# A change to a kernel

A Trainium2 kernel in raw Bass. Each change is traced through the code before it is run; then its result is given, and at the end why.

## The inputs

From the reference program:

~~~python
D_MODEL = 2048
BATCH = 1
SEQ = 1024
DEPTH = 2
CHUNK = 64
Q_BLOCK = 128
N_A_LAYERS = DEPTH // 2
N_B_LAYERS = DEPTH - N_A_LAYERS
MLA_HEADS = 16
MLA_NOPE = 128
MLA_ROPE = 64
MLA_V = 128
Q_RANK = 512
KV_RANK = 512
MLA_WIDTH = MLA_HEADS * MLA_V
MLA_IN = Q_RANK + KV_RANK + MLA_ROPE + MLA_WIDTH
ROPE_THETA = 10000.0
SW_HEADS = 32
SW_KV_HEADS = 4
SW_HEAD_DIM = 64
SW_WIDTH = SW_HEADS * SW_HEAD_DIM
WINDOW = 128
WIN_CHUNKS = WINDOW // CHUNK
ALIBI_MAX_EXP = 8.0
EPS = 1e-6
NEG = -1e30
kernel_name = "yoco_mla_swa_sink_hybrid"
_drawn_inputs = setup_inputs
def setup_inputs(seed: int = 0) -> dict:
    key = jax.random.key(seed)
    ks = jax.random.split(key, 24)
    f32 = jnp.float32
    def w(k, shape, fan_in):
        return jax.random.normal(k, shape, f32) * (fan_in ** -0.5)
    def gain(k, shape):
        return 1.0 + 0.02 * jax.random.normal(k, shape, f32)
    nA, nB = N_A_LAYERS, N_B_LAYERS
    return {
        "x": jax.random.normal(ks[0], (BATCH, SEQ, D_MODEL), f32),
        "a_norm_g": gain(ks[1], (nA, D_MODEL)),
        "a_w_in": w(ks[2], (nA, D_MODEL, MLA_IN), D_MODEL),
        "a_q_norm_g": gain(ks[3], (nA, Q_RANK)),
        "a_w_uq": w(ks[4], (nA, Q_RANK, MLA_HEADS * (MLA_NOPE + MLA_ROPE)), Q_RANK),
        "a_kv_norm_g": gain(ks[5], (nA, KV_RANK)),
        "a_w_ukv": w(ks[6], (nA, KV_RANK, MLA_HEADS * (MLA_NOPE + MLA_V)), KV_RANK),
        "a_qn_g": gain(ks[7], (nA, MLA_NOPE)),
        "a_qr_g": gain(ks[8], (nA, MLA_ROPE)),
        "a_kn_g": gain(ks[9], (nA, MLA_NOPE)),
        "a_kr_g": gain(ks[10], (nA, MLA_ROPE)),
        "a_w_o": w(ks[11], (nA, MLA_WIDTH, D_MODEL), MLA_WIDTH),
        "kv_norm_g": gain(ks[12], (D_MODEL,)),
        "w_kv": w(ks[13], (D_MODEL, 2 * SW_KV_HEADS * SW_HEAD_DIM), D_MODEL),
        "k_norm_g": gain(ks[14], (SW_HEAD_DIM,)),
        "b_norm_g": gain(ks[15], (nB, D_MODEL)),
        "b_w_in": w(ks[16], (nB, D_MODEL, 2 * SW_WIDTH), D_MODEL),
        "b_q_norm_g": gain(ks[17], (nB, SW_HEAD_DIM)),
        "b_sinks": 0.5 * jax.random.normal(ks[18], (nB, SW_HEADS), f32),
        "b_w_o": w(ks[19], (nB, SW_WIDTH, D_MODEL), SW_WIDTH),
    }
def setup_inputs(seed=0):
    import zlib
    import numpy as np
    out = dict(_drawn_inputs(seed))
    spreads = {}
    factors = {'a_norm_g': 8.0,
     'a_q_norm_g': 8.0,
     'a_kv_norm_g': 8.0,
     'a_qn_g': 8.0,
     'a_qr_g': 8.0,
     'a_kn_g': 8.0,
     'a_kr_g': 8.0,
     'kv_norm_g': 8.0,
     'k_norm_g': 8.0,
     'b_norm_g': 8.0,
     'b_q_norm_g': 8.0,
     'b_sinks': 5.718}
    for name, (base, spread) in spreads.items():
        noise = np.random.default_rng([zlib.crc32(name.encode()), seed]).standard_normal(out[name].shape)
        drawn = base * np.exp(spread * noise) if base else spread * noise
        out[name] = __import__('jax').numpy.asarray(drawn.astype(out[name].dtype))
    for name, factor in factors.items():
        out[name] = (out[name] * factor).astype(out[name].dtype)
    return out
~~~

## The kernel

This version passes the check below. Parts that the changes do not touch are left out, as marked.

~~~python
from contextlib import ExitStack
import concourse.bass as bass
from concourse import mybir
F32 = mybir.dt.float32
F32R = mybir.dt.float32r
ALU = mybir.AluOpType
ACT = mybir.ActivationFunctionType
AX = mybir.AxisListType
P = 128
D = 2048
TOK = 1024
NT = TOK // P
BANK = 512
# ... lines 14 to 16 left out
HEADS, NOPE, ROPE, VDIM = 16, 128, 64, 128
QW = NOPE + ROPE
KVW = NOPE + VDIM
GATE_COL = 2 * RANK + ROPE
SCALE_A = float(QW) ** -0.5
SWH, SWKV, SWD, CHUNK = 32, 4, 64, 64
# ... lines 23 to 28 left out
SUB = BANK // P
# ... lines 30 to 34 left out
    first = 0
    for n, run in enumerate(runs):
        count = run["count"]
# ... lines 38 to 40 left out
        after = (runs[n + 1], 0, first + count) if n + 1 < len(runs) else None
# ... lines 42 to 53 left out
    runs = ()
# ... lines 55 to 57 left out
        kt, runs = self.KT, self.runs
# ... lines 59 to 246 left out
        self.summed = sem(f"{name}_summed")
# ... lines 248 to 278 left out
        self.sums = sb("sums", [P, sums])
        self.squared = sem("squared")
        self.summed = sem("summed")
# ... lines 282 to 293 left out
        for _source, squares, _target, sums, _factors in sets:
            nc.vector.tensor_reduce(sums, squares, AX.X, ALU.add).then_inc(self.summed, 1)
        for n, (source, _squares, _target, sums, _factors) in enumerate(sets):
# ... lines 297 to 304 left out
def spread(x, width):
    return x.unsqueeze(len(x.shape)).to_broadcast([*x.shape, width])
# ... lines 307 to 313 left out
        self.products = sem("products")
# ... lines 315 to 319 left out
        nc, half = self.nc, ROPE // 2
# ... lines 321 to 331 left out
        nc, half = self.nc, ROPE // 2
# ... lines 333 to 351 left out
        self.runs = [
            dict(kind="c", width=BANK, count=1, weight=part(0, BANK), gain=gain, swap=True, waits_left=True),
            dict(kind="c", width=BANK, count=1, weight=part(RANK, BANK), gain=gain, swap=True),
            dict(kind="k_r", width=ROPE, count=1, weight=part(2 * RANK, ROPE), gain=gain),
            dict(kind="gate", width=BANK, count=D // BANK, weight=part(GATE_COL, BANK), gain=gain),
        ]
# ... lines 358 to 471 left out
        both = lambda x: x[:, :].rearrange("p (n t) -> p n t", n=2)
# ... lines 473 to 502 left out
        self.runs = [run("q", 0, 1, waits_left=True, **q), run("q", 1, self.PAIRS - 1, **q),
                     run("kv", 0, 1, waits_left=True, **kv), run("kv", 1, self.PAIRS - 1, **kv)]
# ... lines 505 to 524 left out
        half = 2 * NT
# ... lines 526 to 529 left out
        found = []
# ... lines 531 to 547 left out
        kind = run["kind"]
        act.wait_ge(self.out_stored, j * 32 + 16)
        columns = slice(0, QW if kind == "q" else NOPE)
# ... lines 551 to 561 left out
        kind = run["kind"]
# ... lines 563 to 589 left out
        self.runs = [run(0, 1, waits_left=True), run(1, D // BANK - 1)]
# ... lines 591 to 650 left out
        self.runs = [run("kv", io["w_kv"], 0, 1, keep["kv_norm_gain"], waits_left=True),
                     run("q", io["b_w_in"], 0, D // BANK, keep["b_norm_gain"]),
                     run("gate", io["b_w_in"], D, D // BANK, keep["b_norm_gain"])]
# ... lines 654 to 679 left out
        io, kind = self.io, run["kind"]
# ... lines 681 to 685 left out
        half = BANK // 2
# ... lines 687 to 695 left out
class LatentAttention:
    PREPS = 6
    def __init__(self, io, keep):
        self.io, self.keep = io, keep
    def build(self, nc):
        io, keep = self.io, self.keep
        with ExitStack() as ctx:
            sb = lambda n, s, d=F32: ctx.enter_context(nc.sbuf_tensor(f"mla_{n}", s, d))
            ps = lambda n, s: ctx.enter_context(nc.psum_tensor(f"mla_{n}", s, F32))
# ... lines 705 to 718 left out
            neg_max = sb("neg_max", [P, NT])
# ... lines 720 to 726 left out
            og_t = sb("og_t", [P, TOK])
# ... lines 728 to 730 left out
            turn = ps("turn", [P, BANK])
            edge_made = sem("edge_made")
            gain_made = sem("gain_made")
            raw_loaded, gate_loaded = ([sem(f"{n}{b}") for b in range(2)] for n in ("raw_loaded", "gate_loaded"))
# ... lines 735 to 737 left out
            turn_free = sem("turn_free")
# ... lines 739 to 746 left out
            summed = sem("summed")
            inverted = sem("inverted")
            second_taken = sem("second_taken")
            o_taken = sem("o_taken")
            gated = sem("gated")
# ... lines 752 to 776 left out
            def step(h, b, t, lag):
                if t >= lag:
                    return None if known(h, HEADS) else (h, b, t - lag)
                return None if known(h, 0) else (h - 1, 1 - b, NT + t - lag)
# ... lines 781 to 816 left out
            def _(pe):
# ... lines 818 to 822 left out
                def prepare(h, b, u):
                    if u == 0:
                        pe.wait_ge(raw_loaded[b], (h - b) * 24 + 48)
                    tiles = range(u % 2 * SUB, u % 2 * SUB + SUB)
                    raw = kv_raw[b] if u >= 4 else q_raw[b]
                    first = NOPE if u in (2, 3) else 0
                    turn_four(prep_use(h, u), [raw[:, t, first:first + P] for t in tiles])
# ... lines 830 to 848 left out
                def turn_probs(h, t):
                    pe.wait_ge(exped, h * NT + (t + 3))
                    for n in range(2 if wide(t) else 1):
                        pe.wait_ge(p_free[n], h * NT + (t + 1) if n == 0 else h * SUB + (t - SUB + 1))
                        for m in range(n * SUB, min(n * SUB + SUB, t + 1)):
                            last = nc.tensor.transpose(turned[n][:, (m - n * SUB) * P:(m - n * SUB + 1) * P],
                                                       probs[t % 4][:, m * P:(m + 1) * P], ident[:, :])
                        last.then_inc(p_full[n], 1)
# ... lines 857 to 871 left out
                def turn_output(h, b, half):
                    pe.wait_ge(gated, h * NT + (half * SUB + SUB + 2))
                    turn_four(output_use(h, half), [og[b][:, t, :] for t in range(half * SUB, half * SUB + SUB)])
# ... lines 875 to 893 left out
                def body(h, b):
                    for t in range(NT):
                        slot(h, b, t)
                def after(h, b):
                    for t in range(3):
                        slot(h, b, t)
# ... lines 900 to 903 left out
            def _(act):
# ... lines 905 to 907 left out
                def prepare(h, b, u):
                    cols = slice(u % 2 * BANK, u % 2 * BANK + BANK)
                    to, scale = ((qn_hi[b], q_gain_scaled[:, :]), (qr[b], 1.0), (kn_hi[b], k_gain[:, :]))[u // 2]
                    split_hi(prep_use(h, u), prep_hi(h, u), to[:, cols], scale)
                def exp(h, t):
                    act.wait_ge(maxed, h * NT + (t + 1))
                    w = (t + 1) * P
                    nc.scalar.activation(probs[t % 4][:, 0:w], scores[t % 2][:, 0:w], ACT.Exp,
                                         bias=neg_max[:, t:t + 1], accum_out=row_sum[:, t:t + 1]).then_inc(exped, 1)
                def split_probs(h, t):
                    act.wait_ge(summed, h * NT + (t + 1))
                    for n in range(2 if wide(t) else 1):
                        tiles = slice(n * SUB, min(n * SUB + SUB, t + 1))
                        act.wait_ge(p_full[n], h * NT + (t + 1) if n == 0 else h * SUB + (t - SUB + 1))
                        w = (tiles.stop - tiles.start) * P
                        nc.scalar.activation(pt_hi[t % 2][:, tiles, :].rearrange("p a c -> p (a c)"),
                                             turned[n][:, 0:w], ACT.Copy).then_inc(p_hi[n], 1)
                def take_second(h, t):
                    act.wait_ge(summed, h * NT + (t + 3))
                    act.wait_ge(inverted, h * NT + (t + 1))
                    nc.scalar.activation(second[t % 2][:, :], out[:, VDIM:2 * VDIM], ACT.Copy,
                                         scale=inverse[:, t:t + 1]).then_inc(second_taken, 1)
# ... lines 930 to 934 left out
                def slot(h, b, t):
                    if step(h, b, t, 2):
                        at, _, tile = step(h, b, t, 2)
# ... lines 938 to 940 left out
                    if step(h, b, t, 3):
                        at, _, tile = step(h, b, t, 3)
# ... lines 943 to 945 left out
                def body(h, b):
                    for t in range(NT):
                        slot(h, b, t)
                def after(h, b):
                    for t in range(3):
                        slot(h, b, t)
                head_loop(act, body, after)
            @block.vector
            def _(dve):
# ... lines 955 to 961 left out
                def prepare(h, b, u):
                    cols = slice(u % 2 * BANK, u % 2 * BANK + BANK)
                    if u in (2, 3):
                        low = qr[b][ROPE:P, cols]
                        split_lo(prep_hi(h, u), low, low.bitcast(F32), None, rows=slice(ROPE, P))
                    else:
                        hi, lo, scale = (qn_hi[b], qn_lo[b], q_gain_scaled) if u < 2 else (kn_hi[b], kn_lo[b], k_gain)
                        split_lo(prep_hi(h, u), lo[:, cols], hi[:, cols].bitcast(F32), scale[:, :])
                def find_max(h, t):
                    dve.wait_ge(scored, h * NT + (t + 1))
                    nc.vector.tensor_reduce(neg_max[:, t:t + 1], scores[t % 2][:, 0:(t + 1) * P], AX.X, ALU.max,
                                            negate=True).then_inc(maxed, 1)
                def split_probs(h, t):
                    dve.wait_ge(exped, h * NT + (t + 3))
                    nc.vector.reciprocal(inverse[:, t:t + 1], row_sum[:, t:t + 1]).then_inc(inverted, 1)
                    for n in range(2 if wide(t) else 1):
# ... lines 978 to 980 left out
                        flat = lambda x: x[:, tiles, :].rearrange("p a c -> p (a c)")
                        nc.vector.tensor_tensor(flat(pt_lo[t % 2]), turned[n][:, 0:w], flat(pt_hi[t % 2]).bitcast(F32),
                                                ALU.subtract).then_inc(p_free[n], 1)
                def take_output(h, t):
                    dve.wait_ge(second_taken, h * NT + (t + 1))
                    dve.wait_ge(gated, h * NT + (t + 1))
                    nc.vector.scalar_tensor_tensor(out=o[t % 2][:, :], in0=out[:, 0:VDIM], scalar=inverse[:, t:t + 1],
                                                   in1=second[t % 2][:, :], op0=ALU.mult, op1=ALU.add)\
                        .then_inc(o_taken, 1)
                def take_turned(h, half):
                    if half == 0:
                        dve.wait_ge(stored, h * 16 + 16)
                    dve.wait_ge(turn_full, output_use(h, half) + 1)
                    nc.vector.tensor_copy(og_t[:, half * BANK:(half + 1) * BANK], turn[:, :]).then_inc(turn_free, 1)
# ... lines 995 to 1001 left out
                def slot(h, b, t):
                    if not known(h, HEADS):
                        find_max(h, t)
                    if step(h, b, t, 2):
                        at, _, tile = step(h, b, t, 2)
                        split_probs(at, tile)
                    if step(h, b, t, 3):
                        at, _, tile = step(h, b, t, 3)
# ... lines 1010 to 1015 left out
                def body(h, b):
                    for t in range(NT):
                        slot(h, b, t)
                def after(h, b):
                    for t in range(3):
                        slot(h, b, t)
# ... lines 1022 to 1025 left out
            def _(pool):
# ... lines 1027 to 1042 left out
                def apply_gate(h, b, t):
                    if t == 0:
                        pool.wait_ge(gate_loaded[b], (h - b) * 8 + 16)
                    pool.wait_ge(o_taken, h * NT + (t + 2))
                    nc.gpsimd.tensor_tensor(og[b][:, t, :], o[t % 2][:, :], gate[b][:, t, :], ALU.mult)\
                        .then_inc(gated, 1)
                split_v(0, 0)
                def body(h, b):
# ... lines 1051 to 1055 left out
                def after(h, b):
                    for t in range(3):
                        apply_gate(*step(h, b, t, 3))
                head_loop(pool, body, after)
class WindowAttention:
# ... lines 1061 to 1083 stand in the diff
        here = [(k, n) for _t, k, n in self.uses(at) if k in kinds]
        position = 0 if kind is None else here.index((kind, index))
        before = self.PREPS if "prep" in kinds else 0
        if isinstance(h, int):
            return before + position + sum(k in kinds for g in range(h) for _t, k, _n in self.uses(g))
        first = sum(k in kinds for _t, k, _n in self.uses(0))
        return h * len([1 for _t, k, _n in self.uses(1) if k in kinds]) + \
            (before + position + first - len([1 for _t, k, _n in self.uses(1) if k in kinds]))
    def build(self, nc):
        io, keep = self.io, self.keep
        with ExitStack() as ctx:
            sb = lambda n, s, d=F32: ctx.enter_context(nc.sbuf_tensor(f"swa_{n}", s, d))
            ps = lambda n, s: ctx.enter_context(nc.psum_tensor(f"swa_{n}", s, F32))
# ... lines 1097 to 1100 left out
            q_gain = sb("q_gain", [P, 1])
            W, VW = self.KEYS, self.VW
            two = range(2)
# ... lines 1104 to 1122 stand in the diff
            o = [sb(f"o{n}", [P, 4, SWD]) for n in two]
            og = [sb(f"og{b}", [P, NT, 4 * SWD]) for b in two]
            og_t = sb("og_t", [P, 2, TOK])
            scores = [ps(f"scores{n}", [P, 2, BANK]) for n in two]
            turned = ps("turned", [P, BANK])
            turn = ps("turn", [P, BANK])
            out = ps("out", [P, 2, BANK])
            per_head = lambda x, first, end: x[:, :, 0:2 * W].rearrange("p a (b c) -> p a b c", c=W)[:, :, :, first:end]
            out_heads = out[:, :, 0:2 * VW].rearrange("p a (b c) -> p a b c", c=VW)
            four = lambda x: x[:, :].rearrange("p (a b) -> p a b", a=2)
            gain_made = sem("gain_made")
            columns_made = sem("columns_made")
            sink_loaded = sem("sink_loaded")
            raw_loaded = sem("raw_loaded")
            bias_loaded, gate_loaded = ([sem(f"{n}{b}") for b in two] for n in ("bias_loaded", "gate_loaded"))
            turn_full = sem("turn_full")
            turn_hi = sem("turn_hi")
            turn_free = sem("turn_free")
            v_hi_made = sem("v_hi_made")
# ... lines 1142 to 1147 stand in the diff
            exped = sem("exped")
            p_full = sem("p_full")
            p_hi = sem("p_hi")
            p_free = sem("p_free")
            sink_taken = sem("sink_taken")
            summed = sem("summed")
# ... lines 1154 to 1156 left out
            o_taken = sem("o_taken")
            scaled = sem("scaled")
# ... lines 1159 to 1174 stand in the diff
                return u if known(h, 0) else self.number(h - 1, "prep", u, kinds)
            @block.sync
            def _(sp):
                def load_raw(h, kv):
                    sp.dma_start(q_raw[:, :, :], tokens_first(io["proj_b"])[:, :, bass.ds(h * (4 * SWD) + BANK, 4 * SWD)])\
                      .then_inc(raw_loaded, 16)
                    keys = io["proj_b"][:, bass.ds(kv * SWD, SWD)]
                    values = io["proj_b"][:, bass.ds(kv * SWD + SWKV * SWD, SWD)]
                    for half in two:
# ... lines 1184 to 1191 stand in the diff
                    sp.dma_start(gate[b][:, :, :], tokens_first(io["proj_b"])[:, :, bass.ds(h * (4 * SWD) + (BANK + D), 4 * SWD)])\
                      .then_inc(gate_loaded[b], 16)
                sp.dma_start(sink[:, :, :].rearrange("p a b -> p (a b)"), io["sinks"]).then_inc(sink_loaded, 16)
                load_raw(0, 0)
                load_step_data(0, 0)
                sp.wait_ge(turn_free, self.PREPS + 1)
                sp.wait_ge(v_split, 2)
                load_raw(1, 0)
                def body(h, b, kv_after):
                    if not known(h, 0):
                        sp.wait_ge(gated, h * NT + 2)
                    if not known(h, LAST):
                        load_step_data(h + 1, 1 - b)
                        if not known(h, LAST - 1):
                            sp.wait_ge(turn_free, prep_number(h + 1, self.PREPS - 1) + 2)
                            sp.wait_ge(v_split, h * 2 + 4)
                            load_raw(h + 2, kv_after)
                    if not known(h, 0):
                        sp.wait_ge(turn_free, self.number(h, "out", self.OUTS - 1) + 2)
# ... lines 1211 to 1222 left out
            def _(pe):
                def turn_tiles(use, tiles):
                    pe.wait_ge(turn_free, use + 1)
                    for m, tile in enumerate(tiles):
                        last = nc.tensor.transpose(turn[:, m * P:(m + 1) * P], tile, ident[:, :])
                    last.then_inc(turn_full, 1)
                def prepare(h, u):
                    if u == 0:
                        pe.wait_ge(raw_loaded, h * (16 * RAW) + 16 * RAW)
                    tiles = range(u % 2 * SUB, u % 2 * SUB + SUB)
                    raw, col = (k_raw, 0) if u >= 4 else (q_raw, u // 2 * P)
                    turn_tiles(prep_number(h, u), [raw[:, t, col:col + P] for t in tiles])
                def score(h, b, t):
                    if t == 0:
                        pe.wait_ge(turn_free, self.number(h, None, 0) + 1)
                    pe.wait_ge(biased, h * NT + (t + 1))
                    first = CHUNK if t == 0 else 0
                    keys = slice(t * P - CHUNK + first, t * P + P)
                    rows = slice(t * P, t * P + P)
                    for pair in two:
                        for half in two:
                            part = slice(half * SWD, (half + 1) * SWD)
                            to = scores[t % 2][:, half, pair * W + first:(pair + 1) * W]
                            nc.tensor.matmul(to, q_hi[b][part, pair, rows], k_hi[b][part, keys], start=True, stop=False)
                            nc.tensor.matmul(to, q_hi[b][part, pair, rows], k_lo[b][part, keys], start=False, stop=False)
                            last = nc.tensor.matmul(to, q_lo[b][part, pair, rows], k_hi[b][part, keys],
                                                    start=False, stop=True)
# ... lines 1250 to 1261 stand in the diff
                    if t == 0:
# ... lines 1263 to 1269 stand in the diff
                        both = out[:, half, pair * VW:(pair + 1) * VW]
                        high = out[:, half, pair * VW:pair * VW + SWD + 2]
# ... lines 1272 to 1315 stand in the diff
                    cols = slice(u % 2 * BANK, u % 2 * BANK + BANK)
                    to, gain = (k_hi[b][:, cols], k_gain) if u >= 4 else (q_hi[b][:, u // 2, cols], q_gain)
                    act.wait_ge(turn_full, prep_number(h, u) + 1)
                    nc.scalar.activation(to, turn[:, :], ACT.Copy, scale=gain[:, :]).then_inc(turn_hi, 1)
# ... lines 1320 to 1326 stand in the diff
                    act.wait_ge(p_full, h * NT + (t + 1))
# ... lines 1328 to 1336 stand in the diff
                    nc.scalar.activation(second[t % 2][:, :, :].rearrange("p (a b) c -> p a b c", a=2),
                                         out_heads[:, :, :, SWD + 2:VW], ACT.Copy).then_inc(second_taken, 1)
# ... lines 1339 to 1361 stand in the diff
                    cols = slice(u % 2 * BANK, u % 2 * BANK + BANK)
                    hi, lo, gain = (k_hi[b][:, cols], k_lo[b][:, cols], k_gain) if u >= 4 else \
                        (q_hi[b][:, u // 2, cols], q_lo[b][:, u // 2, cols], q_gain)
                    dve.wait_ge(turn_hi, prep_number(h, u, SPLIT) + 1)
# ... lines 1366 to 1375 stand in the diff
                    first = CHUNK if t == 0 else 0
                    dve.wait_ge(scored, h * NT + (t + 1))
                    nc.vector.tensor_tensor(logits[t % 2][:, :, :, first:W], per_head(scores[t % 2], first, W),
                                            bias[b][:, :, :, first:W], ALU.add).then_inc(biased, 1)
                    dve.wait_ge(biased, h * NT + (t + 3))
                    nc.vector.tensor_reduce(four(neg_max[t % 2]), logits[t % 2][:, :, :, first:W + 1], AX.X, ALU.max,
                                            negate=True).then_inc(maxed, 1)
# ... lines 1383 to 1394 stand in the diff
                    nc.vector.tensor_tensor(flat(pt_lo[t % 2]), turned[:, :], flat(pt_hi[t % 2]).bitcast(F32),
                                            ALU.subtract).then_inc(p_free, 1)
                def take_output(h, t):
                    dve.wait_ge(second_taken, h * NT + (t + 1))
                    dve.wait_ge(gated, h * NT + (t + 1))
                    dve.wait_ge(sink_taken, h * NT + (t + 1))
                    nc.vector.tensor_tensor(four(inverse[t % 2]),
                                            out_heads[:, :, :, SWD:SWD + 1].rearrange("p a b c -> p a (b c)"),
                                            four(sink_prob[t % 2]), ALU.add).then_inc(divisor_made, 1)
                    dve.wait_ge(divisor_made, h * NT + (t + 1))
                    nc.vector.reciprocal(inverse[t % 2][:, :], inverse[t % 2][:, :]).then_inc(inverted, 1)
                    nc.vector.tensor_tensor(o[t % 2][:, :, :].rearrange("p (a b) c -> p a b c", a=2),
                                            out_heads[:, :, :, 0:SWD],
                                            second[t % 2][:, :, :].rearrange("p (a b) c -> p a b c", a=2), ALU.add)\
                        .then_inc(o_taken, 1)
                def take_turned(h, x, use):
# ... lines 1411 to 1417 stand in the diff
                dve.wait_ge(gain_made, 1)
# ... lines 1419 to 1449 stand in the diff
                    nc.gpsimd.memset(x[:, :, SWD:SWD + 1].bitcast(F32), 1.0).then_inc(columns_made, 1)
                    nc.gpsimd.memset(x[:, :, SWD + 1:SWD + 2].bitcast(F32), 0.0).then_inc(columns_made, 1)
                nc.gpsimd.memset(ones[:, :], 1.0).then_inc(columns_made, 1)
                pool.wait_ge(columns_made, 9)
                def split_v(h, b):
                    pool.wait_ge(raw_loaded, h * (16 * RAW) + 16 * RAW)
                    if not (isinstance(h, int) and h < 2):
                        pool.wait_ge(summed, (h - 1) * NT + 2)
                    for n, (raw, x) in enumerate(((v_raw, v[b]), (side_raw, v_side[b]))):
                        nc.gpsimd.tensor_tensor(x[:, :, 0:SWD], raw[:, :, :],
                                                ones[0:x.shape[0], :].unsqueeze(1).to_broadcast([x.shape[0], NT, SWD]),
                                                ALU.mult).then_inc(v_hi_made, 1)
                    for n, (raw, x) in enumerate(((v_raw, v[b]), (side_raw, v_side[b]))):
                        pool.wait_ge(v_hi_made, h * 2 + (n + 1))
# ... lines 1464 to 1476 stand in the diff
                        pool.wait_ge(gate_loaded[b], (h - b) * 8 + 16)
                    pool.wait_ge(o_taken, h * NT + (t + 2))
                    x = o[t % 2][:, :, :]
                    nc.gpsimd.tensor_tensor(x, x, spread(inverse[t % 2][:, :], SWD), ALU.mult).then_inc(scaled, 1)
                    pool.wait_ge(scaled, h * NT + (t + 1))
                    to = og[b][:, t, :].rearrange("p (b a c) -> p a b c", a=2, c=SWD)
                    by = gate[b][:, t, :].rearrange("p (b a c) -> p a b c", a=2, c=SWD)
                    nc.gpsimd.tensor_tensor(to, x.rearrange("p (a b) c -> p a b c", a=2), by, ALU.mult)\
                        .then_inc(gated, 1)
                split_v(0, 0)
# ... lines 1487 to 1499 stand in the diff
def encoder(nc, io):
    io = dict(io)
# ... lines 1502 to 1524 left out
def kernel(**inputs):
# ... lines 1526 to 1529 left out
    columns = lambda g: np.ascontiguousarray(g.reshape(-1, P).T)
# ... lines 1531 to 1536 left out
    row, col = np.arange(P)[:, None], np.arange(P + CHUNK)[None, :]
# ... lines 1538 to 1543 left out
    arrays = dict(
# ... lines 1545 to 1550 left out
        sinks=on_all(ordered(a["b_sinks"][0])),
# ... lines 1552 to 1562 left out
~~~

## The check

Each version is built for the chip and then run in the instruction-level simulator with its race detector on. The run must end, and the outputs must be finite and agree with the reference within bounds. A version can fail by a data race, a semaphore race, a deadlock, NaN or inf, wrong values, a read of memory that it has not written, or a refusal by the build. The simulator fills memory that was never written with NaN and refuses most reads of bytes that still belong to an earlier tile.

## Change 1, to the kernel above

~~~diff
--- before.py
+++ after.py
@@ -1061,23 +1061,22 @@
     GROUPS = SWH // 4
     KEYS = P + CHUNK
     PREPS, OUTS = 6, 4
+    OUT_SLOTS = (2, 4, 6, 7)
     VW = 2 * SWD + 2
     def __init__(self, io, keep):
         self.io, self.keep = io, keep
     @classmethod
     def uses(cls, h):
+        if h == cls.GROUPS:
+            return [(0, "side", NT - 2), (1, "side", NT - 1)] + [(3, "out", n) for n in range(cls.OUTS)]
         found = []
         for t in range(NT):
-            if t >= 2:
-                found.append((t, "side", t - 1))
-            elif t == 0 and h != 0:
-                found.append((t, "side", NT - 1))
+            if t >= 3 or (t < 2 and h != 0):
+                found.append((t, "side", (t - 2) % NT))
             if t < cls.PREPS and h != cls.GROUPS - 1:
                 found.append((t, "prep", t))
-            if t >= NT - cls.OUTS and h != 0:
-                found.append((t, "out", t - (NT - cls.OUTS)))
-        if h == cls.GROUPS:
-            found = [(0, "side", NT - 1)] + [(0, "out", n) for n in range(cls.OUTS)]
+            if t in cls.OUT_SLOTS and h != 0:
+                found.append((t, "out", cls.OUT_SLOTS.index(t)))
         return found
     def number(self, h, kind, index, kinds=("side", "prep", "out")):
         at = 1 if not isinstance(h, int) else h
@@ -1104,19 +1103,23 @@
             q_raw = sb("q_raw", [P, NT, 4 * SWD])
             k_raw = sb("k_raw", [P, NT, 2 * SWD])
             v_raw = sb("v_raw", [P, NT, SWD])
-            side_raw = sb("side_raw", [CHUNK, NT, SWD])
+            side_raw = sb("side_raw", [P, NT, SWD])
             gate = [sb(f"gate{b}", [P, NT, 4 * SWD]) for b in two]
             bias = [sb(f"bias{b}", [P, 2, 2, W]) for b in two]
             sink = sb("sink", [P, self.GROUPS, 4])
+            sink_now = sb("sink_now", [P, 4])
             q_hi, q_lo = ([sb(f"{n}{b}", [P, 2, TOK], F32R) for b in two] for n in ("q_hi", "q_lo"))
             k_hi, k_lo = ([sb(f"{n}{b}", [P, TOK], F32R) for b in two] for n in ("k_hi", "k_lo"))
             v = [sb(f"v{b}", [P, NT, VW], F32R) for b in two]
-            v_side = [sb(f"v_side{b}", [CHUNK, NT, VW], F32R) for b in two]
+            v_side = [sb(f"v_side{b}", [P, NT, VW], F32R) for b in two]
             logits = [sb(f"logits{n}", [P, 2, 2, W + 2]) for n in two]
             neg_max = [sb(f"neg_max{n}", [P, 4]) for n in two]
-            probs = [sb(f"probs{n}", [P, 2, 2, W + 2]) for n in two]
+            probs = [sb(f"probs{n}", [P, 4 * CHUNK + 4 * P + 4]) for n in range(4)]
+            parts_of = lambda x: (x[:, 0:4 * CHUNK].rearrange("p (m c) -> p m c", m=4),
+                                  x[:, 4 * CHUNK:4 * W].rearrange("p (m c) -> p m c", m=4),
+                                  x[:, 4 * W:4 * W + 4].unsqueeze(2))
             pt_hi, pt_lo = ([sb(f"{n}{m}", [P, 4, P], F32R) for m in two] for n in ("pt_hi", "pt_lo"))
-            side_hi, side_lo = ([sb(f"{n}{m}", [CHUNK, 4, P], F32R) for m in two] for n in ("side_hi", "side_lo"))
+            side_hi, side_lo = ([sb(f"{n}{m}", [P, 2, P], F32R) for m in two] for n in ("side_hi", "side_lo"))
             sink_prob = [sb(f"sink_prob{n}", [P, 4]) for n in two]
             inverse = [sb(f"inverse{n}", [P, 4]) for n in two]
             second = [sb(f"second{n}", [P, 4, SWD]) for n in two]
@@ -1142,6 +1145,7 @@
             v_split = sem("v_split")
             scored = sem("scored")
             biased = sem("biased")
+            sink_chosen = sem("sink_chosen")
             sinks_put = sem("sinks_put")
             maxed = sem("maxed")
             lowered = sem("lowered")
@@ -1159,16 +1163,21 @@
             gated = sem("gated")
             stored = sem("stored")
             block = ctx.enter_context(nc.Block())
-            RAW = 6
+            RAW = 8
             LAST = self.GROUPS - 1
             known = lambda h, n: isinstance(h, int) and h == n
+            def step(h, b, t, lag):
+                if t >= lag:
+                    return None if known(h, self.GROUPS) else (h, b, t - lag)
+                return None if known(h, 0) else (h - 1, 1 - b, NT + t - lag)
             SPLIT = ("side", "prep")
-            def group_loop(eng, body):
+            def group_loop(eng, body, after):
                 body(0, 0)
                 with eng.Fori(0, (self.GROUPS - 2) // 2) as i:
                     body(i * 2 + 1, 1)
                     body(i * 2 + 2, 0)
                 body(LAST, LAST % 2)
+                after(self.GROUPS, self.GROUPS % 2)
             def uses_in(h, t):
                 return [(kind, n) for slot, kind, n in self.uses(h if isinstance(h, int) else 1) if slot == t]
             def prep_number(h, u, kinds=("side", "prep", "out")):
@@ -1184,8 +1193,9 @@
                         sp.dma_start(k_raw[:, :, half * SWD:(half + 1) * SWD], tokens_first(keys)).then_inc(raw_loaded, 16)
                     sp.dma_start(v_raw[:, :, :], tokens_first(values)).then_inc(raw_loaded, 16)
                     before = values[CHUNK:TOK - CHUNK, :].rearrange("(t p) w -> p t w", p=P)[0:CHUNK, :, :]
-                    sp.dma_start(side_raw[:, 1:NT, :], before).then_inc(raw_loaded, 16)
-                    sp.dma_start(side_raw[:, 0, :], values[0:CHUNK, :]).then_inc(raw_loaded, 16)
+                    for rows in (slice(0, CHUNK), slice(CHUNK, P)):
+                        sp.dma_start(side_raw[rows, 1:NT, :], before).then_inc(raw_loaded, 16)
+                        sp.dma_start(side_raw[rows, 0, :], values[0:CHUNK, :]).then_inc(raw_loaded, 16)
                 def load_step_data(h, b):
                     sp.dma_start(bias[b][:, :, :, :].rearrange("p a b c -> p (a b c)"),
                                  io["alibi"][:, bass.ds(h * (4 * W), 4 * W)]).then_inc(bias_loaded[b], 16)
@@ -1250,12 +1260,12 @@
                     last.then_inc(scored, 1)
                 def turn_side(h, t, use):
                     pe.wait_ge(exped, h * NT + (t + 1))
-                    turn_tiles(use, [probs[t % 2][:, half, pair, 0:P] for half in two for pair in two])
+                    turn_tiles(use, [probs[t % 4][:, half * P:(half + 1) * P] for half in two])
                 def turn_probs(h, t):
                     pe.wait_ge(exped, h * NT + (t + 1))
                     pe.wait_ge(p_free, h * NT + (t + 1))
-                    for m, (half, pair) in enumerate([(half, pair) for half in two for pair in two]):
-                        last = nc.tensor.transpose(turned[:, m * P:(m + 1) * P], probs[t % 2][:, half, pair, CHUNK:W],
+                    for m in range(4):
+                        last = nc.tensor.transpose(turned[:, m * P:(m + 1) * P], parts_of(probs[t % 4])[1][:, m, :],
                                                    ident[:, :])
                     last.then_inc(p_full, 1)
                 def weigh(h, b, t, side_use):
@@ -1263,7 +1273,7 @@
                         pe.wait_ge(v_split, h * 2 + 2)
                     pe.wait_ge(o_taken, h * NT + (t + 1))
                     pe.wait_ge(p_free, h * NT + (t + 2))
-                    if t >= 1:
+                    if side_use is not None:
                         pe.wait_ge(turn_free, side_use + 2)
                     for m in range(4):
                         half, pair = m // 2, m % 2
@@ -1272,44 +1282,46 @@
                         products = [(both, pt_hi[t % 2][:, m, :], v[b][:, t, :]),
                                     (high, pt_lo[t % 2][:, m, :], v[b][:, t, 0:SWD + 2])]
                         if t >= 1:
-                            products += [(both, side_hi[t % 2][:, m, :], v_side[b][:, t, :]),
-                                         (high, side_lo[t % 2][:, m, :], v_side[b][:, t, 0:SWD + 2])]
+                            keys = slice(pair * CHUNK, (pair + 1) * CHUNK)
+                            products += [(both, side_hi[t % 2][keys, half, :], v_side[b][keys, t, :]),
+                                         (high, side_lo[t % 2][keys, half, :], v_side[b][keys, t, 0:SWD + 2])]
                         for n, (to, weights, values) in enumerate(products):
                             last = nc.tensor.matmul(to, weights, values, start=n == 0, stop=n == len(products) - 1,
                                                     skip_group_check=True)
                     last.then_inc(summed, 1)
                 def turn_output(h, b, x, use):
-                    first = x % 2 * SUB
+                    first = x // 2 * SUB
                     pe.wait_ge(gated, h * NT + (first + SUB + 2))
-                    turn_tiles(use, [og[b][:, t, x // 2 * P:x // 2 * P + P] for t in range(first, first + SUB)])
+                    turn_tiles(use, [og[b][:, t, x % 2 * P:x % 2 * P + P] for t in range(first, first + SUB)])
                 for u in range(self.PREPS):
                     prepare(0, u)
                 pe.wait_ge(columns_made, 9)
+                def slot(h, b, t):
+                    if not known(h, self.GROUPS):
+                        score(h, b, t)
+                    older, oldest = step(h, b, t, 2), step(h, b, t, 3)
+                    for kind, n in uses_in(h, t):
+                        if kind == "side":
+                            turn_side(older[0], n, self.number(h, kind, n))
+                    if older:
+                        turn_probs(older[0], older[2])
+                    if oldest:
+                        at, parity, tile = oldest
+                        waits = tile >= 1 and t >= 1
+                        weigh(at, parity, tile, self.number(h, "side", tile) if waits else None)
+                    for kind, n in uses_in(h, t):
+                        if kind == "prep":
+                            prepare(h + 1, n)
+                        if kind == "out":
+                            turn_output(h - 1, 1 - b, n, self.number(h, kind, n))
                 def body(h, b):
                     for t in range(NT):
-                        score(h, b, t)
-                        for kind, n in uses_in(h, t):
-                            if kind == "side":
-                                turn_side(h - 1 if t == 0 else h, n, self.number(h, kind, n))
-                        if t >= 1 or not known(h, 0):
-                            turn_probs(h if t >= 1 else h - 1, (t - 1) % NT)
-                        for kind, n in uses_in(h, t):
-                            if kind == "prep":
-                                prepare(h + 1, n)
-                            if kind == "out":
-                                turn_output(h - 1, 1 - b, n, self.number(h, kind, n))
-                        if t >= 2:
-                            weigh(h, b, t - 2, self.number(h, "side", t - 2) if t >= 3 else None)
-                        elif not known(h, 0):
-                            weigh(h - 1, 1 - b, NT - 2 + t, self.number(h, "side", NT - 1))
-                group_loop(pe, body)
-                h, b = LAST, LAST % 2
-                turn_side(h, NT - 1, self.number(h + 1, "side", NT - 1))
-                turn_probs(h, NT - 1)
-                weigh(h, b, NT - 2, self.number(h + 1, "side", NT - 1))
-                weigh(h, b, NT - 1, self.number(h + 1, "side", NT - 1))
-                for x in range(self.OUTS):
-                    turn_output(h, b, x, self.number(h + 1, "out", x))
+                        slot(h, b, t)
+                def after(h, b):
+                    pe.wait_ge(turn_free, self.number(h, None, 0) + 1)
+                    for t in range(4):
+                        slot(h, b, t)
+                group_loop(pe, body, after)
             @block.scalar
             def _(act):
                 def prepare(h, b, u):
@@ -1320,7 +1332,7 @@
                 def split_side(h, t, use):
                     act.wait_ge(summed, h * NT + (t + 1))
                     act.wait_ge(turn_full, use + 1)
-                    nc.scalar.activation(side_hi[t % 2][:, :, :].rearrange("p a c -> p (a c)"), turn[0:CHUNK, :],
+                    nc.scalar.activation(side_hi[t % 2][:, :, :].rearrange("p a c -> p (a c)"), turn[:, 0:2 * P],
                                          ACT.Copy).then_inc(turn_hi, 1)
                 def split_probs(h, t):
                     act.wait_ge(summed, h * NT + (t + 1))
@@ -1328,9 +1340,8 @@
                     nc.scalar.activation(pt_hi[t % 2][:, :, :].rearrange("p a c -> p (a c)"), turned[:, :],
                                          ACT.Copy).then_inc(p_hi, 1)
                 def exp(h, t):
-                    first = CHUNK if t == 0 else 0
-                    act.wait_ge(lowered, h * NT + (t + 1))
-                    x = probs[t % 2][:, :, :, first:W + 1]
+                    act.wait_ge(lowered, h * NT + (t + 3))
+                    x = probs[t % 4][:, 4 * CHUNK if t == 0 else 0:]
                     nc.scalar.activation(x, x, ACT.Exp).then_inc(exped, 1)
                 def take_second(h, t):
                     act.wait_ge(summed, h * NT + (t + 3))
@@ -1339,23 +1350,27 @@
                 act.wait_ge(gain_made, 1)
                 for u in range(self.PREPS):
                     prepare(0, 0, u)
+                def slot(h, b, t):
+                    older, oldest = step(h, b, t, 2), step(h, b, t, 3)
+                    for kind, n in uses_in(h, t):
+                        if kind == "side":
+                            split_side(older[0], n, self.number(h, kind, n))
+                    if older:
+                        split_probs(older[0], older[2])
+                    if oldest:
+                        take_second(oldest[0], oldest[2])
+                    for kind, n in uses_in(h, t):
+                        if kind == "prep":
+                            prepare(h + 1, 1 - b, n)
+                    if not known(h, self.GROUPS):
+                        exp(h, t)
                 def body(h, b):
                     for t in range(NT):
-                        for kind, n in uses_in(h, t):
-                            if kind == "side":
-                                split_side(h - 1 if t == 0 else h, n, self.number(h, kind, n))
-                        if t >= 1 or not known(h, 0):
-                            split_probs(h if t >= 1 else h - 1, (t - 1) % NT)
-                        exp(h, t)
-                        if t < self.PREPS and not known(h, LAST):
-                            prepare(h + 1, 1 - b, t)
-                        if t >= 2 or not known(h, 0):
-                            take_second(h if t >= 2 else h - 1, (t - 2) % NT)
-                group_loop(act, body)
-                split_side(LAST, NT - 1, self.number(LAST + 1, "side", NT - 1))
-                split_probs(LAST, NT - 1)
-                take_second(LAST, NT - 2)
-                take_second(LAST, NT - 1)
+                        slot(h, b, t)
+                def after(h, b):
+                    for t in range(3):
+                        slot(h, b, t)
+                group_loop(act, body, after)
             @block.vector
             def _(dve):
                 def prepare(h, b, u):
@@ -1366,10 +1381,14 @@
                     nc.vector.scalar_tensor_tensor(out=lo, in0=turn[:, :], scalar=gain[:, :], in1=hi.bitcast(F32),
                                                    op0=ALU.mult, op1=ALU.subtract).then_inc(turn_free, 1)
                 def find_max(h, b, t):
+                    if t == 0:
+                        nc.vector.tensor_copy(sink_now[:, :], sink[:, bass.ds(h, 1), :].rearrange("p a b -> p (a b)"))\
+                            .then_inc(sink_chosen, 1)
+                    dve.wait_ge(lowered, h * NT + (t + 1))
                     if t < 2:
+                        dve.wait_ge(sink_chosen, h + 1)
                         nc.vector.tensor_copy(logits[t][:, :, :, W:W + 1].rearrange("p a b c -> p a (b c)"),
-                                              four(sink[:, bass.ds(h, 1), :].rearrange("p a b -> p (a b)")))\
-                          .then_inc(sinks_put, 1)
+                                              four(sink_now)).then_inc(sinks_put, 1)
                         dve.wait_ge(sinks_put, h * 2 + (t + 1))
                     if t == 0:
                         dve.wait_ge(bias_loaded[b], (h - b) * 8 + 16)
@@ -1383,12 +1402,11 @@
                 def split_side(h, t, hi_use):
                     dve.wait_ge(turn_hi, hi_use + 1)
                     flat = lambda x: x[:, :, :].rearrange("p a c -> p (a c)")
-                    nc.vector.tensor_tensor(flat(side_lo[t % 2]), turn[0:CHUNK, :], flat(side_hi[t % 2]).bitcast(F32),
+                    nc.vector.tensor_tensor(flat(side_lo[t % 2]), turn[:, 0:2 * P], flat(side_hi[t % 2]).bitcast(F32),
                                             ALU.subtract).then_inc(turn_free, 1)
                 def split_probs(h, t):
                     dve.wait_ge(exped, h * NT + (t + 1))
-                    nc.vector.tensor_copy(four(sink_prob[t % 2]),
-                                          probs[t % 2][:, :, :, W:W + 1].rearrange("p a b c -> p a (b c)"))\
+                    nc.vector.tensor_copy(sink_prob[t % 2][:, :], probs[t % 4][:, 4 * W:4 * W + 4])\
                       .then_inc(sink_taken, 1)
                     dve.wait_ge(p_hi, h * NT + (t + 1))
                     flat = lambda x: x[:, :, :].rearrange("p a c -> p (a c)")
@@ -1411,7 +1429,7 @@
                     if x == 0:
                         dve.wait_ge(stored, h * 16 + 16)
                     dve.wait_ge(turn_full, use + 1)
-                    nc.vector.tensor_copy(og_t[:, x // 2, x % 2 * BANK:(x % 2 + 1) * BANK], turn[:, :])\
+                    nc.vector.tensor_copy(og_t[:, x % 2, x // 2 * BANK:(x // 2 + 1) * BANK], turn[:, :])\
                         .then_inc(turn_free, 1)
                 nc.vector.tensor_scalar(q_gain[:, :], keep["q_head_gain"][:, :], SCALE_B, None, ALU.mult)\
                     .then_inc(gain_made, 1)
@@ -1419,31 +1437,32 @@
                 dve.wait_ge(sink_loaded, 16)
                 for u in range(self.PREPS):
                     prepare(0, 0, u)
+                def slot(h, b, t):
+                    older, oldest = step(h, b, t, 2), step(h, b, t, 3)
+                    if not known(h, self.GROUPS):
+                        find_max(h, b, t)
+                    for kind, n in uses_in(h, t):
+                        if kind == "side":
+                            split_side(older[0], n, self.number(h, kind, n, SPLIT))
+                    if older:
+                        split_probs(older[0], older[2])
+                    if oldest:
+                        take_output(oldest[0], oldest[2])
+                    for kind, n in uses_in(h, t):
+                        if kind == "prep":
+                            prepare(h + 1, 1 - b, n)
+                        if kind == "out":
+                            take_turned(h - 1, n, self.number(h, kind, n))
                 def body(h, b):
                     for t in range(NT):
-                        find_max(h, b, t)
-                        for kind, n in uses_in(h, t):
-                            if kind == "side":
-                                split_side(h, n, self.number(h, kind, n, SPLIT))
-                        if t >= 1 or not known(h, 0):
-                            split_probs(h if t >= 1 else h - 1, (t - 1) % NT)
-                        for kind, n in uses_in(h, t):
-                            if kind == "prep":
-                                prepare(h + 1, 1 - b, n)
-                            if kind == "out":
-                                take_turned(h - 1, n, self.number(h, kind, n))
-                        if t >= 2 or not known(h, 0):
-                            take_output(h if t >= 2 else h - 1, (t - 2) % NT)
-                group_loop(dve, body)
-                split_side(LAST, NT - 1, self.number(LAST + 1, "side", NT - 1, SPLIT))
-                split_probs(LAST, NT - 1)
-                take_output(LAST, NT - 2)
-                take_output(LAST, NT - 1)
-                for x in range(self.OUTS):
-                    take_turned(LAST, x, self.number(LAST + 1, "out", x))
+                        slot(h, b, t)
+                def after(h, b):
+                    for t in range(4):
+                        slot(h, b, t)
+                group_loop(dve, body, after)
             @block.gpsimd
             def _(pool):
-                for start, count in ((turn_free, 1), (biased, 2), (p_free, 1), (summed, 2), (o_taken, 1), (gated, 2),
+                for start, count in ((turn_free, 1), (biased, 2), (lowered, 2), (p_free, 1), (summed, 2), (o_taken, 1), (gated, 2),
                                      (stored, 16)):
                     pool.sem_inc(start, count)
                 for x in (*v, *v_side):
@@ -1464,13 +1483,12 @@
                         nc.gpsimd.tensor_tensor(x[:, :, SWD + 2:VW], raw[:, :, :], x[:, :, 0:SWD].bitcast(F32),
                                                 ALU.subtract).then_inc(v_split, 1)
                 def lower(h, t):
-                    first = CHUNK if t == 0 else 0
                     pool.wait_ge(maxed, h * NT + (t + 1))
-                    for half in two:
-                        last = nc.gpsimd.tensor_tensor(probs[t % 2][:, half, :, first:W + 1],
-                                                       logits[t % 2][:, half, :, first:W + 1],
-                                                       spread(neg_max[t % 2][:, 2 * half:2 * half + 2], W + 1 - first),
-                                                       ALU.add)
+                    by_head = logits[t % 2][:, :, :, :].rearrange("p a b c -> p (a b) c")
+                    side, own, sinks = parts_of(probs[t % 4])
+                    for to, first, end in (() if t == 0 else ((side, 0, CHUNK),)) + ((own, CHUNK, W), (sinks, W, W + 1)):
+                        last = nc.gpsimd.tensor_tensor(to, by_head[:, :, first:end],
+                                                       spread(neg_max[t % 2][:, :], end - first), ALU.add)
                     last.then_inc(lowered, 1)
                 def apply_gate(h, b, t):
                     if t == 0:
@@ -1487,13 +1505,14 @@
                 def body(h, b):
                     for t in range(NT):
                         lower(h, t)
-                        if t >= 2 or not known(h, 0):
-                            apply_gate(h if t >= 2 else h - 1, b if t >= 2 else 1 - b, (t - 2) % NT)
+                        if step(h, b, t, 3):
+                            apply_gate(*step(h, b, t, 3))
                         if t == 3 and not known(h, LAST):
                             split_v(h + 1, 1 - b)
-                group_loop(pool, body)
-                for t in (NT - 2, NT - 1):
-                    apply_gate(LAST, LAST % 2, t)
+                def after(h, b):
+                    for t in range(3):
+                        apply_gate(*step(h, b, t, 3))
+                group_loop(pool, body, after)
 SCRATCH = dict(c_t=(2 * RANK, TOK), side_a=(TOK, 2 * ROPE + D), q_a=(TOK, HEADS * QW),
                kv_a=(TOK, HEADS * KVW), o_a_t=(D, TOK), x2_t=(D, TOK), proj_b=(TOK, BANK + 2 * D),
                o_b_t=(D, TOK))
~~~

### Trace

1. The diff, in order.
- `uses`: "side" moves to slot t of tile t-2, "out" to slots 2, 4, 6, 7, and the table for h = 8 is replaced.
- Buffers: `side_raw` and `v_side` grow to 128 rows; `sink_now` is new; `probs` becomes 4 × [128, 772]; `side_hi/lo` become [128, 2, 128].
- `sink_chosen` is added, RAW goes 6→8, and `step` and `after` are added.
- SP: the side DMAs are doubled over rows 0-63 and 64-127.
- PE: side transposes go from 4 to 2; probs and weigh run at lags 2 and 3; side operands start at partition 0 or 64; out tiles are reordered.
- ACT, DVE, Pool: same lags; `exp` waits `lowered` +3; `find_max` waits `lowered`; `lower` writes the three parts; `lowered` starts at 2.

2. Use numbering. uses(0) has sides 1..5 at t = 3..7 and preps 0..5. uses(1) is side6, prep0; side7, prep1; prep2, out0; side1, prep3; side2, prep4, out1; side3, prep5; side4, out2; side5, out3. Each slot on PE issues side, then prep, then out, which is the list order. `turn_hi` counts side and prep only, and ACT keeps that order under SPLIT. For the tail, uses(8) gives side6 at 0, side7 at 1 and four outs at 3. PE and DVE run `range(4)`; ACT and Pool need only 3. Numbering agrees everywhere.

3. Does `weigh` ever run before `side_lo` exists? `waits = tile >= 1 and t >= 1` drops the wait at t=0, where tile 5 of h-1 is weighed. Its side use belongs to h-1 slot 7. `score(h,b,0)` runs earlier on PE and waits `turn_free >= number(h, None, 0)+1`, meaning every earlier use is finished, tile 5 included. For h=8 no score runs, and `after` supplies the same wait. At t=1 and 2, tiles 6 and 7 are found in uses(h); at t=3, tile 0 has no side part.

4. Layout. `parts_of` gives columns 0-255 (side), 256-767 (own), 768-771 (sinks). Head m = 2·half + pair in both `by_head` and `neg_max`. The transpose of columns half·128.. puts pair 0 on partitions 0-63 and pair 1 on 64-127, matching `keys = slice(pair * CHUNK, ...)` on both `side_hi` and `v_side`. Both matmul operands start at the same partition, 0 or 64. `v_side` rows 64-127 come from the second DMA pair; `split_v` uses `x.shape[0]`, now 128, and the memsets of columns 64 and 65 cover all its rows. At t=0, `exp` starts at column 256, so unwritten side columns are never read.

5. Can row tiles at 0 and 64 collide in one `out` bank? The Trainium skill's PSUM page says different row tiles of one tiling mode must not write one bank together. The sequence for half 0 is: full-K pair, rows 0-63 pair, full-K pair for m=1, rows 64-127 pair. The two row tiles are separated by full-array matmuls that need every row group, and the tensor engine page says MATMULs start and complete in program order. `start=True` for m=1 clears bits over m=0's already finished columns, which loses nothing.

6. WAR on `probs[t%4]`. `lower(t)` waits `maxed(t)`. DVE slot t-2 performed split_side and split_probs of tile t-4, behind `turn_hi` and `p_hi`, so both sets of PE reads had ended. DVE slot t-1 ran `take_output(t-4)`, which waits `sink_taken`. All readers precede `find_max(t)`.

7. WAR on `logits[t%2]` and `neg_max[t%2]`. `lowered >= h*NT+t+1` from a start of 2 means t-1 tiles of this group lowered, through tile t-2. At t=0 that is tile 6 of h-1, and at t=1 tile 7. The sink column is written after that wait. The earlier `sink_now` copy overwrites bytes last read by the h-1 copies, whose `sinks_put` was awaited; its own reads wait `sink_chosen >= h+1`. `exp(t)` waits `t+3`, so tile t has been lowered.

8. Two-slot buffers. `side_hi` and `pt_hi`: ACT waits `summed` for weigh(x-2). `sink_prob` for x is written in slot x+2; take_output(x-2), with its `divisor_made` wait, was in slot x+1. `o` and `inverse` are held by `gated >= tile+1`, meaning tile-2 is gated. `second` is rewritten only after weigh(x), which waited for take_output(x-1).

9. Deadlock, middle slot t. PE: score(t), side(t-2), probs(t-2), weigh(t-3), prep, out. DVE `find_max(t)` needs score(t) and lower(t-2), both earlier. `split_probs(t-2)` needs exp(t-2), two slots old. weigh(t-3) needs `p_free` and `turn_free` of t-3, from DVE slot t-1. take_second(t-3) needs weigh(t-3), issued before prep. ACT's exp(t), last in its slot, needs only find_max and lower of t. out0 at t=2 needs tiles 0-3 of h-1 gated, long past; out2 at t=6 needs tile 7, gated in Pool slot 2. No cycle appears.

10. Loads. `load_raw` issues q 1 + k 2 + v 1 + side 4 = 8 DMAs, equal to RAW. Refills wait `v_split` and the last prep. `split_v(h+1)` in slot 3 waits `summed >= h*NT+2`, all of h-1 weighed; the last of those weighs is in PE slot 2. Gate loads wait all h-1 gates. `take_turned` swaps x//2 and x%2 just as `turn_output` does, so `og_t` keeps its layout. The final store lies in lines left out.

11. Space and legality. Growth is 4×3088−6208 for probs, −4096 for side, +16: about 2 KiB, and the printed buffers total some 161 KiB per partition. Pool operands are [128,4,w] in SBUF. ACT and DVE read `turn[:, 0:256]`, inside one bank.

12. Weighing. The riskiest new access is weigh at t=0 reading tile 5's `side_lo` with no wait of its own; `pe.wait_ge(turn_free, self.number(h, None, 0) + 1)` closes it. The second risk is the 64-row tile in a shared bank, separated by full-row matmuls. No fault is found, so a pass is expected.

Verdict before the run: it passes the check (chance of passing: 86 in 100).

### Result

The version failed with a data race.

~~~text
PsumBankConflict: PSUM bank conflict (core 0): PE WRITE(swa_out) and the earlier PE WRITE(swa_out) both use PSUM bank 6, partitions 0-31, and nothing orders them: the earlier instruction is PE instruction #12704 and engine PE is only synchronized with PE instructions through #12682. PSUM collision: two Tensor Engine matmuls from different row tiles (stationary operands at SBUF partitions 0 and 64, tiling mode 64x128) write the same PSUM bank quadrant (partitions 0-127 and 0-127) without ordering. The PE array runs different row tiles of one tiling mode concurrently; on trn2 this is NRT error 1004 (PSUM_COLLISION) at 4 or more fp32 columns per matmul and silently wrong sums at 1-2 columns.
Prior Instruction I-12779 :  PE Matmult out=[dt.float32@swa_out_set:[[1024, 128], [1, 66]]] in=[dt.float32r@swa_v_side0_set+130:[[1040, 64], [1, 66]], dt.float32r@swa_side_lo1_set:[[256, 64], [1, 128]]] start_tensor_calc=False stop_tensor_calc=True tile_size=(64, 128) tile_position=(0, 0) 
Current Instruction I-12782 :  PE Matmult out=[dt.float32@swa_out_set+130:[[1024, 128], [1, 130]]] in=[dt.float32r@swa_v_side0_set+66690:[[1040, 64], [1, 130]], dt.float32r@swa_side_hi1_set+16384:[[256, 64], [1, 128]]] start_tensor_calc=False stop_tensor_calc=False tile_size=(64, 128) tile_position=(64, 0) 
~~~

## Trying a fix

Current I-12782 is tile 1's `side_hi` product for half 0, pair 1: offset 16384 is 64 rows of 256, 66690 is 64*1040+130, and output offset 130 is `VW`. Prior I-12779 is pair 0's `side_lo` product from row 0. Both write bank 6. The two own-key products between them are on the same queue and wait for nothing, so step 5 was wrong to take them as ordering. The line `keys = slice(pair * CHUNK, (pair + 1) * CHUNK)` set it off: `half` picks the bank, `pair` the rows; half 1 has the same slip in bank 7. Here a repair needs a completion wait or an explicit drain, or one 64-row tile per bank. Packing side heads by pair, then half, gives each bank its own rows, as `score` does, without a new semaphore. `parts_of`, `lower` and `weigh` must agree.

~~~diff
--- before.py
+++ after.py
@@ -1116,5 +1116,5 @@
             neg_max = [sb(f"neg_max{n}", [P, 4]) for n in two]
             probs = [sb(f"probs{n}", [P, 4 * CHUNK + 4 * P + 4]) for n in range(4)]
-            parts_of = lambda x: (x[:, 0:4 * CHUNK].rearrange("p (m c) -> p m c", m=4),
+            parts_of = lambda x: (x[:, 0:4 * CHUNK].rearrange("p (b a c) -> p a b c", a=2, c=CHUNK),
                                   x[:, 4 * CHUNK:4 * W].rearrange("p (m c) -> p m c", m=4),
                                   x[:, 4 * W:4 * W + 4].unsqueeze(2))
@@ -1283,7 +1283,7 @@
                                     (high, pt_lo[t % 2][:, m, :], v[b][:, t, 0:SWD + 2])]
                         if t >= 1:
-                            keys = slice(pair * CHUNK, (pair + 1) * CHUNK)
-                            products += [(both, side_hi[t % 2][keys, half, :], v_side[b][keys, t, :]),
-                                         (high, side_lo[t % 2][keys, half, :], v_side[b][keys, t, 0:SWD + 2])]
+                            keys = slice(half * CHUNK, (half + 1) * CHUNK)
+                            products += [(both, side_hi[t % 2][keys, pair, :], v_side[b][keys, t, :]),
+                                         (high, side_lo[t % 2][keys, pair, :], v_side[b][keys, t, 0:SWD + 2])]
                         for n, (to, weights, values) in enumerate(products):
                             last = nc.tensor.matmul(to, weights, values, start=n == 0, stop=n == len(products) - 1,
@@ -1487,5 +1487,8 @@
                     by_head = logits[t % 2][:, :, :, :].rearrange("p a b c -> p (a b) c")
                     side, own, sinks = parts_of(probs[t % 4])
-                    for to, first, end in (() if t == 0 else ((side, 0, CHUNK),)) + ((own, CHUNK, W), (sinks, W, W + 1)):
+                    if t >= 1:
+                        nc.gpsimd.tensor_tensor(side, logits[t % 2][:, :, :, 0:CHUNK],
+                                                spread(four(neg_max[t % 2]), CHUNK), ALU.add)
+                    for to, first, end in ((own, CHUNK, W), (sinks, W, W + 1)):
                         last = nc.gpsimd.tensor_tensor(to, by_head[:, :, first:end],
                                                        spread(neg_max[t % 2][:, :], end - first), ALU.add)
~~~

Rows 0-63 now write only bank 6 and rows 64-127 only bank 7, so no two 64-row tiles meet in one bank. Each 128-column transpose holds one pair, with half 0 on the lower partitions, matching the new slices. `v_side` holds the same values in both row halves. Counts and space stay as they were. The new risks are the side operands with three free dimensions on Pool, a shape `apply_gate` already uses, and a later fault that this one hid. Chance of passing: 86 in 100.

The patched version passed the check.

The run confirms that fixing each 64-row tile to its own `out` bank ends the conflict, and that the new packing gives right values. It proves no hunk alone, and the patched version was not run on a chip. The fault is cured without an added wait, and nothing of the change is given up. One correction: "Rows 0-63 now write only bank 6" holds for the 64-row side products; the own-key products read all 128 rows in both banks. No other printed place needs mending.

## Why change 1 failed

The Trainium skill's PSUM page gives the rule: different row tiles may not write one bank at the same time, and software must separate them. Before the change every side operand started at partition 0 of a 64-row tensor, so only one 64-row tile wrote each `out` bank. Whether the full-row matmuls in between separate the writes on a chip was not run.

The trace in hindsight. Step 5 went wrong. It named the two row tiles, the shared `out` bank and the rule, then set the rule aside with "The two row tiles are separated by full-array matmuls that need every row group". That was an inference. The completion order it cited, from the tensor engine page, stands beside that page's account of row tiles starting about 4 ns apart, and the PSUM page leaves separation of different row tiles to software.

The printed code offered a comparison: `score` also works from partitions 0 and 64 by `half`, and it writes `scores[t % 2][:, half, ...]`, one bank per row tile. The changed `weigh` split rows by `pair` but banks by `half`, with no wait inside its m loop. Step 12 ranked this place second and kept the inference.

The counts in steps 2 and 7 hold on recount, as does the growth in step 11 (12352 − 6208 − 4096 + 16 = 2064 bytes).

To carry over. When a change makes matmuls use different row tiles, here with operands starting at partitions 0 and 64, list which bank each row tile writes. Where two of them of one tiling mode write the same partitions of one bank, require a separate bank, or a wait for the earlier matmul's completion or an explicit drain between them. Full-row matmuls issued in between are not accepted as an order by this checker.
